# A change to a kernel

A Trainium2 kernel in Tile. Each change is traced through the code before it is run; then its result is given, and at the end why.

## The inputs

From the reference program:

~~~python
D_MODEL = 1024
BATCH = 1
SEQ = 256
DEPTH = 2
N_A_LAYERS = DEPTH // 2
N_B_LAYERS = DEPTH - N_A_LAYERS
A_HEADS = 8
A_HEAD_DIM = 128
A_WIDTH = A_HEADS * A_HEAD_DIM
A_CONV = 4
A_CHUNK = 64
B_HEADS = 16
B_GROUPS = 2
B_HPG = B_HEADS // B_GROUPS
B_HEAD_DIM = 64
B_WIDTH = B_HEADS * B_HEAD_DIM
N_BRANCH = 3
L_CMP = 32
CMP_STRIDE = 16
CMP_HIDDEN = 256
L_SLC = 64
N_SEL = 16
WINDOW = 512
Q_BLOCK = 64
NUM_BUCKETS = 32
MAX_DISTANCE = 128
EPS = 1e-6
NEG_INF = -1e30
SEL_BOOST = 1e9
CHUNK = 64
N_MIXERS = 2
N_SB_LAYERS = (DEPTH + 1) // 2
N_RG_LAYERS = DEPTH // 2
SB_HEADS = 16
SB_HEAD_DIM = D_MODEL // SB_HEADS
Q_BLOCK_2 = 128
RG_WIDTH = D_MODEL
RG_BLOCKS = 16
RG_BLOCK_DIM = RG_WIDTH // RG_BLOCKS
RG_CONV = 4
RG_C = 8.0
D_FF = 4 * D_MODEL
_drawn_inputs = setup_inputs
def setup_inputs(seed=0):
    out = dict(first_inputs(seed))
    for name, value in second_inputs(seed + 1).items():
        if name != "x":
            out[name + "_2"] = value
    return out
def setup_inputs(seed=0):
    import zlib
    import numpy as np
    out = dict(_drawn_inputs(seed))
    spreads = {}
    factors = {'rel_bias': 4.528,
     'ada_b': 2.994,
     'norm_g': 6.985,
     'a_onorm_g': 8.0,
     'kv_norm_g': 8.0,
     'cmp_pos_k': 8.0,
     'cmp_pos_v': 8.0,
     'cmp_k_w1': 4.197,
     'cmp_k_w2': 4.169,
     'norm_mix_2': 5.027,
     'norm_mlp_2': 3.659,
     'rg_conv_b_2': 5.342,
     'rg_b_a_2': 64.0,
     'rg_b_x_2': 49.05,
     'norm_final_2': 7.561}
    for name, (base, spread) in spreads.items():
        noise = np.random.default_rng([zlib.crc32(name.encode()), seed]).standard_normal(out[name].shape)
        drawn = base * np.exp(spread * noise) if base else spread * noise
        out[name] = __import__('jax').numpy.asarray(drawn.astype(out[name].dtype))
    for name, factor in factors.items():
        out[name] = (out[name] * factor).astype(out[name].dtype)
    return out
~~~

## The kernel

This version passes the check below. Parts that the changes do not touch are left out, as marked.

~~~python
import math
from contextlib import ExitStack
import numpy as np
import concourse.bass as bass
import concourse.tile as tile
from concourse import mybir
from concourse._compat import with_exitstack
F32 = mybir.dt.float32
F32R = mybir.dt.float32r
AF = mybir.ActivationFunctionType
OP = mybir.AluOpType
PSUM = bass.MemoryType.PSUM
DRAM = bass.MemoryType.DRAM
P = 128
T = 256
NB = 8
D = 1024
BIG = 1e30
EPS = 1e-6
NC = 15
_V = {}
def _vec_layout():
    at = 0
    for name, n in [
        ("ada_b0", 24), ("ada_b1", 24), ("norm_g0", 8), ("norm_g1", 8), ("kv_g", 8), ("final_g", 8),
        ("mix0", 8), ("mix1", 8), ("mlp0", 8), ("mlp1", 8), ("norm_final", 8), ("aconv", 96), ("rconv", 32),
        ("rconv_b", 8), ("rb_a", 8), ("rb_x", 8), ("lam", 8), ("onorm", 1), ("pos_k", 16), ("pos_v", 16),
        ("dt", 1), ("alog", 1),
    ]:
        _V[name] = (at, n)
        at += n
    return at
NV = _vec_layout()
_C = {}
def _const_layout():
    at = 0
    for name, n in [
        ("ident", 128), ("dmask", 128), ("lvl", 512), ("lv0", 32), ("bd32", 128), ("idp", 32), ("sel127", 128),
        ("flip", 128), ("rowmask", 1), ("sbmask", 384), ("lrev", 128),
    ]:
        _C[name] = (at, n)
        at += n
    return at
NCST = _const_layout()
def _consts():
    c = np.zeros((P, NCST), np.float32)
    def put(name, a):
        at, n = _C[name]
        c[:, at:at + n] = np.asarray(a, np.float32).reshape(P, n)
# ... lines 50 to 71 left out
def _bias_consts():
# ... lines 73 to 79 left out
    for k in range(384):
        if d[k] >= 0:
            c[b[k], k] = 1.0
        else:
            c[32:, k] = BIG
    return c
@with_exitstack
def block_kernel(ctx, tc, I, out, stop=None):
    nc = tc.nc
    pe, act, dve, pool, sync = nc.tensor, nc.scalar, nc.vector, nc.gpsimd, nc.sync
    cst = ctx.enter_context(tc.tile_pool(name="cst", bufs=1))
    wp = ctx.enter_context(tc.tile_pool(name="wp", bufs=4))
    xp = ctx.enter_context(tc.tile_pool(name="xp", bufs=2))
    sp = ctx.enter_context(tc.tile_pool(name="sp", bufs=2))
    psm = ctx.enter_context(tc.tile_pool(name="psm", bufs=2, space=PSUM))
    psd = ctx.enter_context(tc.tile_pool(name="psd", bufs=6, space=PSUM))
    dram = ctx.enter_context(tc.tile_pool(name="dram", bufs=1, space=DRAM))
    vec = cst.tile([P, NV], F32, name="vec")
    sync.dma_start(vec, I["vecs"])
    cc = cst.tile([P, NCST - 512], F32, name="cc")
    ones = cst.tile([P, P], F32, name="ones")
    pool.memset(ones, 1.0)
    def V(name, i=None):
        at, n = _V[name]
        return vec[:, at:at + n] if i is None else vec[:, at + i:at + i + 1]
    def C(name, a=0, n=None):
        at, m = _C[name]
        return cc[:, at + a:at + (m if n is None else a + n)]
    ident = C("ident")
    def bank():
        return psd.tile([P, 512], F32, name="bk")
    def load(name, u, p=None):
        raw = p.tile([P, D], F32, name="raw") if p else wp.tile([P, D], F32, name="raw", bufs=6)
        sync.dma_start(raw, I[name][u])
        return raw
    def split_w(raw_u, eng=None, p=wp):
        b = 4
        H = p.tile([P, 1024], F32R, name="wH", bufs=b)
        L = p.tile([P, 1024], F32R, name="wL", bufs=b)
        act.activation(H, raw_u, AF.Copy)
        (eng or dve).tensor_tensor(L, raw_u, H, OP.subtract)
        return H, L
    def units(name, us, on_pool=lambda u: False, ahead=1, raw=(), first=()):
        yield from first[:-ahead]
        q = list(first[-ahead:])
        for i, u in enumerate(us):
            q.append(split_w(raw[i] if i < len(raw) else load(name, u), pool if on_pool(u) else dve))
            if len(q) > ahead:
                yield q.pop(0)
        yield from q
    PE_ORDER = {mybir.EngineType.PE}
    early = []
    def ahead_of(name=None, us=()):
        if name:
            early.append([split_w(load(name, u), pool, wx) for u in us])
    clock = [0.0]
    queue = []
    def start(gen, wait=0.0):
        queue.append([clock[0] + wait, gen])
    def later(wait, cost, fn):
        def gen():
            fn()
            yield cost, None
        start(gen(), wait)
    def spend(cost):
        clock[0] += cost
        while queue:
            e = min(queue, key=lambda e: e[0])
            if e[0] > clock[0]:
                break
            cost, wait = next(e[1], (0.0, None))
            clock[0] += cost
            if wait is None:
                queue.remove(e)
            else:
                e[0] = clock[0] + wait
    def drain():
        while queue:
            spend(0.1)
    def proj(ps, W, X):
        for k in range(NB):
            proj_k(ps, W, X, k)
            spend(0.327)
    def proj_many(pss, Ws, X):
        for k in range(NB):
            for ps, W in zip(pss, Ws):
                proj_k(ps, W, X, k)
    def proj_k(ps, W, X, k, fresh=True, last=True):
        h, l = [w[:, k * P:(k + 1) * P] for w in W]
        xH, xL = X[0][k], X[1][k]
        pe.matmul(ps, h, xH, start=fresh and k == 0, stop=False)
        pe.matmul(ps, h, xL, start=False, stop=False)
        pe.matmul(ps, l, xH, start=False, stop=last and k == NB - 1)
    def split_x(x, k, g=None, tag="x"):
        H = xp.tile([P, T], F32R, name=f"{tag}H{k}")
        L = xp.tile([P, T], F32R, name=f"{tag}L{k}")
        if g is None:
            act.activation(H, x, AF.Copy)
            dve.tensor_tensor(L, x, H, OP.subtract)
        else:
            act.activation(H, x, AF.Copy, scale=g)
            dve.scalar_tensor_tensor(L, x, g, H, OP.mult, OP.subtract)
        return H, L
    def split_all(xs, g=None, tag="x"):
        r = [split_x(x, k, None if g is None else g(k), tag) for k, x in enumerate(xs)]
        return [a for a, _ in r], [b for _, b in r]
    def add_split(X, x, k, g=None):
        for a, b in zip(X, split_x(x, k, g)):
            a.append(b)
    def proj_t(ps, Ws, X, t, nk, n, u0=0, pin=False):
        for u, (H, L) in enumerate(Ws):
            for i in range(nk):
                k = (u0 + u) * nk + i
                h, l = H[:, i * n:(i + 1) * n], L[:, i * n:(i + 1) * n]
                s = slice(t * P, (t + 1) * P)
                first = pe.matmul(ps, X[0][k][:, s], h, start=(k == 0), stop=False)
                if pin and u + i == 0:
                    tc.keep_in_program_order(first)
                pe.matmul(ps, X[1][k][:, s], h, start=False, stop=False)
                pe.matmul(ps, X[0][k][:, s], l, start=False, stop=(k == NB - 1))
    class OutProj:
        def __init__(self, name, n=NB, on_pool=lambda u: False):
            self.u, self.n, self.k = units(name, range(n), on_pool), n, 0
            self.acc = None
        def step(self, y):
            if self.acc is None:
                self.acc = [p.tile([P, 512], F32, name=m).rearrange("p (a t) -> p a t", a=2)
                            for p, m in ((psm, "mm"), (psm, "mm"), (psd, "bk"), (psd, "bk"))]
            H, L = next(self.u)
            yH, yL = y
            end = self.k == self.n - 1
            for n in range(NB):
                o = self.acc[n // 2][:, n % 2, :]
                s = slice(n * P, (n + 1) * P)
                pe.matmul(o, H[:, s], yH, start=self.k == 0 and n % 2 == 0, stop=False)
                pe.matmul(o, H[:, s], yL, start=False, stop=False)
                pe.matmul(o, L[:, s], yH, start=False, stop=end and n % 2 == 1)
                spend(0.327)
            self.k += 1
        def out(self, n):
            return self.acc[n // 2][:, n % 2, :]
    def rsqrt(y, x, tag):
        n = int(np.prod(x.shape[1:]))
        t = sp.tile([P, 2, 16], F32, name=tag + "n")
        hx, t = t[:x.shape[0], 0, :n], t[:x.shape[0], 1, :n]
        if len(x.shape) == 3:
            hx, t = [v.rearrange("p (a b) -> p a b", a=x.shape[1]) for v in (hx, t)]
        i32 = mybir.dt.int32
# ... lines 228 to 230 left out
        for _ in range(3):
            if n <= 2:
# ... lines 233 to 235 left out
                for i in range(n):
                    c = slice(i, i + 1)
                    dve.scalar_tensor_tensor(y[:, c], t[:, c], 1.5, y[:, c], OP.add, OP.mult)
            else:
                dve.tensor_tensor(t, y, y, OP.mult)
                dve.tensor_tensor(t, t, hx, OP.mult)
                dve.scalar_tensor_tensor(y, t, 1.5, y, OP.add, OP.mult)
    def row_of(ps, col):
        return pe.transpose(ps, col.to_broadcast([P, P]), ident)
    class Stats:
        def __init__(self, n=1):
            self.ps = bank()[:, 0:2 * n].rearrange("p (t n) -> p t n", t=2)
            self.acc = []
        def square(self, x, k, g=1.0):
            s = xp.tile([P, T], F32, name=f"h{k}", bufs=1)
            act.activation(s, x, AF.Square, scale=g)
            if k:
                pool.tensor_tensor(self.acc[-1], self.acc[-1], s, OP.add)
            else:
                self.acc.append(s)
        def squares(self, xs, g=None):
            for k, x in enumerate(xs):
                self.square(x, k, g(k) if g else 1.0)
        def add(self, x, k):
            s = xp.tile([P, T], F32, name=f"h{k}", bufs=1)
            act.activation(s, x, AF.Square)
            for t in range(2):
                pe.matmul(self.ps[:, t, :], s[:, t * P:(t + 1) * P], ones[:, 0:1], start=k == 0 and t == 0, stop=k == NB - 1 and t == 1)
        def sums(self):
            for i, sq in enumerate(self.acc):
                for t in range(2):
                    pe.matmul(self.ps[:, t, i:i + 1], sq[:, t * P:(t + 1) * P], ones[:, 0:1], start=True, stop=True)
        def rstd_cols(self, tag):
            ms = sp.tile([P, 2], F32, name="ms")
            dve.tensor_scalar(ms, self.ps[:, :, 0], 1.0 / D, EPS, OP.mult, OP.add)
            rc = sp.tile([P, 2], F32, name=tag + "c")
            rsqrt(rc, ms, "ms")
            return rc
        def rstd(self, tag):
            rc = self.rstd_cols(tag)
            return rows_of(rc, tag), rc
    def rows_of(rc, tag):
        ps = psd.tile([P, T], F32, name="bk")
        for t in range(2):
            tc.keep_in_program_order(row_of(ps[:, t * P:(t + 1) * P], rc[:, t:t + 1]))
        r = sp.tile([P, T], F32, name=tag)
        act.activation(r, ps, AF.Copy)
        return r
    def lockstep(lanes, n=1):
        for _ in range(n):
            for l in list(lanes):
                if next(l, 1) == 1:
                    lanes.remove(l)
    def finish(xs):
        for k in range(NB):
            sync.dma_start(out[:, k, :], xs[k])
    def table(name):
        tc.keep_in_program_order(act.preload_act_table_set(name))
    table("natural_log_exp_and_others")
    crow = wp.tile([P, D], F32, name="raw", bufs=6)
    sync.dma_start(crow, I["c"].partition_broadcast(P))
    sil = cst.tile([P, D], F32, name="sil")
# ... lines 298 to 300 left out
    mods = [cst.tile([P, 24], F32, name=f"mod{l}") for l in range(2)]
    def ada(l, u, p=None):
        raw = load("ada", 24 * l + u, p)
        dve.tensor_tensor_reduce(out=raw, in0=raw, in1=sil, scale=1.0, scalar=V(f"ada_b{l}", u), op0=OP.mult, op1=OP.add,
                                 accum_out=mods[l][:, u:u + 1])
    def scale_(l, k):
        return mods[l][:, 2 * k:2 * k + 1]
    def shift_(l, k):
        return mods[l][:, 2 * k + 1:2 * k + 2]
    def gate_(l, k):
        return mods[l][:, 16 + k:17 + k]
    with ExitStack() as ph:
        ph.enter_context(tc.manual_schedule(engines={mybir.EngineType.PE, mybir.EngineType.SP}))
        dp = ph.enter_context(tc.tile_pool(name="dp", bufs=1))
        gs = dp.tile([P, NB], F32, name="gs")
        gb = dp.tile([P, NB], F32, name="gb")
        wba = dp.tile([P, NB, 64], F32, name="wba")
        with tc.tile_pool(name="ap", bufs=7) as ap:
            sync.dma_start(cc[:, 0:P], I["consts"][:, 0:P])
            x = []
            xa = xp.tile([P, NB, T], F32, name="r", bufs=1)
# ... lines 322 to 326 left out
            X = [], []
            for k in range(NB):
# ... lines 329 to 338 left out
                if k in (1, 2, 3):
                    for i in range(2):
                        u = len(w0)
                        w0.append(split_w(load("a_in", u), pool if i else dve, ap if u > 1 else wp))
                hk = xp.tile([P, T], F32, name=f"h{k}", bufs=1)
                pool.tensor_tensor(hk, x[k], rs, OP.mult)
                dve.scalar_tensor_tensor(gs[:, k:k + 1], scale_(0, k), 1.0, V("norm_g0", k), OP.add, OP.mult)
                act.activation(hk, hk, AF.Identity, bias=shift_(0, k), scale=gs[:, k:k + 1])
                add_split(X, hk, k)
                h.append(hk)
                if k == 3:
                    sync.dma_start(wba, I["w_ba"])
                for j in range(4) if k == 3 else [k] if k > 3 else []:
                    for i in range(6):
                        proj_k(ps0[i], w0[i], X, j, fresh=i % 2 == 0, last=i % 2 == 1)
                    pe.matmul(ba, wba[:, j, :], h[j], start=(j == 0), stop=(j == NB - 1))
            sync.dma_start(cc[:, P:], I["consts"][:, P:NCST - 512])
        order = list(range(24, 26)) + list(range(6, 24)) + list(range(26, 32))
        wu = units("a_in", order, on_pool=lambda u: True, raw=[load("a_in", u) for u in order[:6]])
        dq = ph.enter_context(tc.tile_pool(name="dq", bufs=2))
        coef = dp.tile([64, 1], F32, name="coef")
        lg = dp.tile([64, T], F32, name="lg")
        t1 = dp.tile([64, T], F32, name="lgt")
# ... lines 362 to 375 left out
        gcd = dram.tile([8, T], F32, name="gcd")
        sync.dma_start(gcd, lg[ar, :])
        E = dp.tile([P, 8, 2, P], F32, name="E")
        sync.dma_start(E, bass.AP(tensor=gcd[:].tensor, offset=gcd[:].offset, ap=[[0, P], [T, 8], [1, T]]))
        cb = dp.tile([P, 2, 64], F32, name="cb")
        gc = cb[:, :, 32:40]
        ngc = dp.tile([P, 2, 8], F32, name="ngc")
        eg = dp.tile([P, 8], F32, name="eg")
        egl = dp.tile([P, 8], F32, name="egl")
        fac = dp.tile([P, 2, 4, 2, 2], F32, name="fac")
        beta = dp.tile([P, 2, 8], F32, name="beta")
        pool.memset(fac, 128.0 ** -0.5)
        def decay():
            pcb = psd.tile([P, 2, 64], F32, name="bk")
# ... lines 390 to 398 left out
            pgl = psd.tile([P, 8], F32, name="bk")
# ... lines 400 to 404 left out
        awc = dp.tile([P, 96], F32, name="awc")
        dve.tensor_scalar(awc, V("aconv"), 0.5, None, OP.mult)
        ong = dp.tile([P, 1], F32, name="ong")
        dve.tensor_scalar(ong, V("onorm"), 0.5, None, OP.mult)
        qkv = {}
        oh = dp.tile([P, 4, 4], F32, name="oh")
        pool.memset(oh, 0.0)
        for i in range(4):
            pool.memset(oh[:, i, i:i + 1], 1.0)
        prow = {}
        def qkv_block(pr, i):
# ... lines 416 to 418 left out
            else:
                ps = psm.tile([P, T], F32, name="mm")
                proj(ps, next(wu), X)
            y = dq.tile([P, T], F32, name="cv", bufs=3)
            w = [awc[:, b + 24 * t:b + 24 * t + 1] for t in range(4)]
# ... lines 424 to 426 left out
            f = dq.tile([P, T], F32, name=f"qkv{i}", bufs=4 if i in (2, 3) else 2)
# ... lines 428 to 431 left out
            if i < 4:
                sq = dq.tile([P, T], F32, name="sq", bufs=3)
                act.activation(sq, f, AF.Square)
                def sums():
                    if i == 0:
                        prow[pr] = bank()
                    pe.matmul(prow[pr][0:4, 0:T], oh[:, i], sq, start=i == 0, stop=i == 3)
                    if i == 3:
                        start(prepare(pr, pr % 2), 0.5)
                later(4.5 if pr else 8.0, 0.43, sums)
        lv = C("lvl").rearrange("p (n b t) -> p n b t", n=4, b=4)
        bd32 = C("bd32").rearrange("p (b t) -> p b t", b=4)
        idp = C("idp")
        hc = [(h2, c) for h2 in range(2) for c in range(2)]
        def prepare(pr, lane):
# ... lines 447 to 449 left out
            col = dq.tile([P, 4, 2, 4], F32, name=f"col{lane}")
            rr, rf, xs = col[:, 0], col[:, 1], col[:, 2]
            nr = dq.tile([P, T], F32, name="sq", bufs=3)[0:4]
# ... lines 453 to 463 left out
            with tc.issue_after(last.ins):
                for d in hd:
                    pool.tensor_tensor(E[:, d], E[:, d], dm, OP.add)
                    for c in range(2):
                        act.activation(E[:, d, c], E[:, d, c], AF.Exp, bias=ngc[:, c, d:d + 1])
            yield 0.1, 3.5
            ma = dq.tile([P, 2, 2, 2, P], F32, name=f"ma{lane}")
            kq = dq.tile([P, 2, 2, 2, P], F32, name="kq", bufs=1)
# ... lines 472 to 481 left out
            rv = dq.tile([P, 2, 3, P], F32, name=f"rv{lane}")
# ... lines 483 to 498 left out
            q1 = dq.tile([P, 2, P], F32, name=f"q1{lane}")
# ... lines 500 to 503 left out
        def four(a):
            return a.unsqueeze(1).to_broadcast([P, 4, 32])
        def delta(pr, lane):
# ... lines 507 to 509 left out
            mb = dq.tile([P, 4, P], F32, name=f"mb{lane}", bufs=1)
            dve.tensor_tensor(mb, ma[:, :, :, 0, :].rearrange("p h c t -> p (h c) t"),
                              C("bd32").unsqueeze(1).to_broadcast([P, 4, P]), OP.mult)
            uc = dq.tile([P, 2, 4, 32], F32, name=f"qs{lane}", bufs=1)
# ... lines 514 to 520 left out
            for n in range(1, 5):
# ... lines 522 to 524 left out
                z = dq.tile([P, 4, 4, 32], F32, name=f"z{lane}", bufs=1)
# ... lines 526 to 535 left out
            pz = bank()[:, 0:P].rearrange("p (n t) -> p n t", n=4)
            for i, (h2, c) in enumerate(hc):
                for e, o in zip(ev, od):
                    pe.matmul(pz[o, i], ma[e, h2, c, 0, o], uc[e, 1, i], start=True, stop=True)
            z = dq.tile([P, 4, 64], F32, name=f"vn0{lane}", bufs=1)[:, :, 0:32]
            for o in od:
                act.activation(z[o], pz[o], AF.Copy)
            u = dq.tile([P, 4, P], F32, name=f"mb{lane}", bufs=1)
            ti = dq.tile([P, 4, 64], F32, name=f"S{lane}", bufs=1)[0:64]
# ... lines 545 to 558 left out
            pw = bank()[:, 0:T].rearrange("p (n t) -> p n t", n=4)
            for i, (h2, c) in enumerate(hc):
                pe.matmul(pw[64:128, i], ma[0:64, h2, c, 0, 64:128], ti[:, i], start=True, stop=True)
            w = dq.tile([P, 4, 64], F32, name=f"qs{lane}", bufs=1)
# ... lines 563 to 571 left out
            vn0 = dq.tile([P, 2, P], F32, name=f"vn0{lane}", bufs=1)
# ... lines 573 to 577 left out
            S = dq.tile([P, 2, P], F32, name=f"S{lane}", bufs=1)
# ... lines 579 to 585 left out
            r1 = dq.tile([P, 2, P], F32, name=f"z{lane}", bufs=1)
# ... lines 587 to 592 left out
            qs = dq.tile([P, 2, P], F32, name=f"qs{lane}", bufs=1)
# ... lines 594 to 599 left out
            vn1 = dq.tile([P, 2, P], F32, name=f"S{lane}", bufs=1)
# ... lines 601 to 607 left out
            o = dq.tile([P, 2, 3, P], F32, name=f"rv{lane}")[:, :, 0:2]
            ss = dq.tile([P, 2, 2, 2], F32, name=f"ss{lane}")
            act.activation(o[:, 0], po[:, 0], AF.Copy)
            dve.tensor_tensor(o[:, 1], po[:, 1], qs, OP.add)
            for c in range(2):
                for h2 in range(2):
                    act.activation(sp.tile([P, T], F32, name="sq")[:, 0:P], o[:, c, h2, :], AF.Square, accum_out=ss[:, 0, c, h2:h2 + 1])
# ... lines 615 to 626 left out
            oT = dq.tile([P, 2, T], F32, name=f"ma{lane}")
# ... lines 628 to 631 left out
        def z_block(hd):
            ps = psm.tile([P, T], F32, name="mm")
            proj(ps, next(wu), X)
            e = xp.tile([P, T], F32, name=f"h{hd}", bufs=1)
            act.activation(e, ps, AF.Tanh, scale=0.5)
            dve.scalar_tensor_tensor(e, e, 1.0, ps, OP.add, OP.mult)
            return e
        sz = []
        for pr in range(4):
            for i in range(6):
                qkv_block(pr, i)
                if pr == 0 and i < 2:
                    sz.append(z_block(i))
            if pr < 2:
                start(delta(pr, pr % 2))
        ys = []
        op = OutProj("a_out", on_pool=lambda u: True)
        def y_split():
            hd = len(ys)
            if hd < len(sz) and o_all[hd // 2] is not None:
                y = dq.tile([P, T], F32, name="cv", bufs=3)
                dve.tensor_tensor(y, o_all[hd // 2][:, hd % 2, :], sz[hd], OP.mult)
                ys.append(split_x(y, hd, ong))
        for hd in range(2, 8):
            sz.append(z_block(hd))
            y_split()
        for hd in range(8):
            while len(ys) <= hd:
                spend(0.1)
                y_split()
# ... lines 662 to 669 left out
        S = [], []
# ... lines 671 to 676 left out
    with ExitStack() as ph:
        np_ = ph.enter_context(tc.tile_pool(name="np", bufs=1))
        cs = ExitStack()
        cp = cs.enter_context(tc.tile_pool(name="cp", bufs=1))
        bc = cp.tile([48, 384], F32, name="bc")
        sync.dma_start(bc[0:32], I["bias_c"][0:32])
        rbm = cp.tile([16, 384], F32, name="rbm")
        sync.dma_start(rbm, I["bias_c"][32:48])
        rb = cp.tile([32, 16], F32, name="rb")
# ... lines 686 to 689 left out
        bd = dram.tile([16, 384], F32, name="bd")
        sync.dma_start(bd, rbm)
        Bn = np_.tile([P, 16, T], F32, name="Bn")
        for a in range(0, 16, 4):
            src = bd[a:a + 4, :]
            sync.dma_start(Bn[:, a:a + 4, :], bass.AP(tensor=src.tensor, offset=src.offset,
                                                      ap=[[1, P], [384, 4], [1, T]]))
        ku = units("kv_b", range(4), on_pool=lambda u: True)
        kps = [bank()[:, 0:T] for _ in range(4)]
        for i in (0, 2):
            proj_many(kps[i:i + 2], [next(ku), next(ku)], S)
            if i == 0:
                st.sums()
# ... lines 703 to 706 left out
        VV = np_.tile([P, 2, T], F32, name="VV")
        vu = list(units("kv_v", range(2), on_pool=lambda u: True))
        vps = [psm.tile([P, T], F32, name="mm") for _ in range(2)]
        rs, rc = st.rstd("rs")
        for t in range(2):
            proj_t(vps[t], vu, S, t, 4, T, pin=True)
        gs = np_.tile([P, NB], F32, name="gs")
        h = []
        X = [], []
        for k in range(NB):
            hk = xp.tile([P, T], F32, name=f"h{k}", bufs=1)
# ... lines 718 to 720 left out
            add_split(X, hk, k)
            h.append(hk)
        for t in range(2):
            act.activation(VV[:, t, :], vps[t], AF.Copy, scale=rc[:, t:t + 1])
        KK = cp.tile([P, 2, T], F32, name="KK")
# ... lines 726 to 728 left out
        def stack_k(x, name):
            H = [np_.tile(list(x.shape), F32R, name=f"{name}{g}") for g in range(2)]
            L = np_.tile(list(x.shape), F32R, name=f"{name}L")
            for g in range(2):
                act.activation(H[g][half[g]], x[half[g]], AF.Copy)
                act.activation(H[g][half[1 - g]], x[half[g]], AF.Copy)
                dve.tensor_tensor(L[half[g]], x[half[g]], H[g][half[g]], OP.subtract)
            return H, L
        def score(ps, q, g, k):
            pe.matmul(ps, q, k[0], start=True, stop=False)
            pe.matmul(ps, q[half[g]], k[1], start=False, stop=True)
        KH, KL = stack_k(KK, "KK")
        tk = [cp.tile([P, 2, T], F32, name=f"tk{i}") for i in range(2)]
        for i in range(2):
            for g in range(2):
                r = slice(64 * g, 64 * g + 64)
                dve.tensor_tensor(tk[i][0:64, g, :], kps[i][r], rs[r], OP.mult)
                dve.tensor_tensor(tk[i][64:128, g, 0:T - 1], kps[i][r, 1:], rs[r, 1:], OP.mult)
        kc = cp.tile([P, 16], F32, name="kc")
        pool.memset(kc, 0.0)
        vc = np_.tile([16, P], F32, name="vc")
        w2 = np_.tile([P, 2, 2, 64], F32, name="w2")
        sync.dma_start(w2, I["cmp_w2"])
        def compress(i):
            blk = cp.tile([P, 16, 2, 16], F32, name="blk", bufs=2)
            pool.memset(blk, 0.0)
            for g in range(2):
                tv = tk[i][:, g, :].rearrange("p (c i w) -> p i c w", i=8, w=2)
                for a in range(2):
                    pos = V("pos_v" if i else "pos_k")[:, 8 * a:8 * a + 8]
                    pool.tensor_tensor(blk[:, 8 * a:8 * a + 8, g, 0:NC], tv[:, :, a:a + NC, 0],
                                       pos.unsqueeze(2).to_broadcast([P, 8, NC]), OP.add)
            blk = blk.rearrange("p m g c -> p m (g c)")
            b2 = cp.tile([P, 16, 2, 32], F32R, name="b2", bufs=2)
            act.activation(b2[:, :, 0], blk, AF.Copy)
            dve.tensor_tensor(b2[:, :, 1], blk, b2[:, :, 0], OP.subtract)
            ps = bank()[0:64, 0:T]
            for u, (H, L) in enumerate(units("cmp_w1", range(4 * i, 4 * i + 4), on_pool=lambda u: u%2==0)):
                for m in range(4):
                    c = slice(m * T, m * T + T)
                    def high(**k):
                        pe.matmul(ps, b2[:, 4 * u + m].rearrange("p a c -> p (a c)"), H[:, c], **k)
                    if u + m == 0:
                        high(start=True, stop=False)
                    pe.matmul(ps[0:32], b2[:, 4 * u + m, 0], L[:, c], start=False, stop=False)
                    if u + m > 0:
                        high(start=False, stop=u + m == 6)
                yield 0.86, 3.0
            hd = cp.tile([32, T], F32, name="hd", bufs=2)
            act.activation(hd, ps[32:64], AF.Copy)
            dve.tensor_tensor(hd, hd, ps[0:32], OP.add)
            ht = cp.tile([32, T], F32, name="ht", bufs=2)
            act.activation(ht, hd, AF.Tanh, scale=0.5)
            dve.scalar_tensor_tensor(ht, ht, 1.0, hd, OP.add, OP.mult)
            yield 0.0, 2.2
            pht = bank().rearrange("p (a t) -> p a t", a=2)
            for hh in range(2):
                pe.transpose(pht[:, hh, 0:32], ht[:, hh * P:hh * P + P], ident[0:32, 0:32])
            hs = cp.tile([P, 2, 32], F32, name="hs", bufs=2)
            act.activation(hs, pht[:, :, 0:32], AF.Copy)
            yield 0.2, 0.6
            pc = bank()
            for g in range(2):
                for hh in range(2):
                    b = hs[:, hh, g * 16:g * 16 + NC]
                    if i == 0:
                        pe.matmul(pc[64 * g:64 * g + 64, 0:NC], w2[:, 0, hh, :], b, start=(hh == 0), stop=(hh == 1))
                    else:
                        pe.matmul(pc[0:NC, 64 * g:64 * g + 64], b, w2[:, 1, hh, :], start=(hh == 0), stop=(hh == 1))
            if i == 0:
                act.activation(kc[:, 0:NC], pc[:, 0:NC], AF.Copy, scale=0.5)
                kcs.extend(stack_k(kc, "kc"))
            else:
                act.activation(vc[0:NC], pc[0:NC, 0:P], AF.Copy, scale=0.5)
            yield 0.9, None
        wg = cp.tile([P, NB, 48], F32, name="wg")
        sync.dma_start(wg, I["w_gate"])
        G = np_.tile([P, 2, 3, 16], F32, name="G")
        def gates():
            pg = bank()
            for t in range(2):
                for k in range(NB):
                    pe.matmul(pg[:, 48 * t:48 * t + 48], h[k][:, t * P:(t + 1) * P], wg[:, k, :],
                              start=(k == 0), stop=(k == NB - 1))
            gr = cp.tile([P, 96], F32, name="gr")
            act.activation(gr, pg[:, 0:96], AF.Copy)
            yield 3.4, 0.6
            pg = bank()
            pe.matmul(pg[:, 0:96], C("flip"), gr, start=True, stop=True)
            act.activation(G.rearrange("p t b h -> p (t b h)"), pg[:, 0:96], AF.Tanh, scale=0.5)
            dve.tensor_scalar(G, G, 1.0, 0.25, OP.add, OP.mult)
            dve.tensor_scalar(G[:, 0, 0, :], G[:, 0, 0, :], C("rowmask"), None, OP.mult)
            yield 0.2, None
        kcs = []
        seq = [0, 1, 2, 3]
        for j in range(NB):
            seq.extend(range(8 + 3 * j, 11 + 3 * j))
            if j < 4:
                seq.append(4 + j)
        bu = units("b_in", seq, ahead=1, on_pool=lambda u: False)
        q = []
        def query():
            j = len(q)
            ps = psm.tile([P, T], F32, name="mm")
            proj(ps, next(bu), X)
            qj = [np_.tile([P, T], F32R, name=f"q{j}{g}") for g in range(2)]
            for g in range(2):
                a, b, c = [v.rearrange("p (t x) -> p t x", t=2) for v in (qj[g][half[g]], qj[g][half[1 - g]], ps[half[g]])]
                act.activation(a, c[:, :, ::-1], AF.Copy, scale=-0.125)
                dve.scalar_tensor_tensor(b, c[:, :, ::-1], -0.125, a, OP.mult, OP.subtract)
            q.append(qj)
        ph.enter_context(tc.manual_schedule(engines=PE_ORDER))
        start(compress(0), 2.0)
        for j in range(4):
            query()
            if j == 1:
                start(compress(1), 2.0)
            if j == 2:
                start(gates(), 0.0)
        drain()
        cs.close()
        nq = ph.enter_context(tc.tile_pool(name="nq", bufs=2))
        y_all = [None] * NB
        flip = C("flip")
        def heads(j):
            N0 = nq.tile([P, 2, 288], F32, name="N0")
            N1 = nq.tile([P, 2, 512], F32, name="N1")
            st = nq.tile([P, 2, 2, 2, 3], F32, name="st")
            mn, sm = st[:, 0], st[:, 1]
            Pv = []
            for g in range(2):
                hd = 8 * g + j
# ... lines 861 to 866 left out
                B = Bn[:, hd, :]
# ... lines 868 to 872 left out
                ]
                Pv.append(pv)
                for t in range(2):
                    for b in range(3):
# ... lines 877 to 886 left out
            for g in range(2):
                for t in range(2):
                    for b in range(3):
                        n = Pv[g][t][b][0]
                        (dve if t else pool).tensor_scalar(n, n, sm[:, g, t, b:b + 1], None, OP.mult)
            yield 1.1, 9
            pts = []
            for g in range(2):
                pt = nq.tile([P, 2, 384], F32, name="pt")
                pc_ = nq.tile([16, T], F32, name="pc")
                for b in range(2):
# ... lines 898 to 903 left out
                    if b == 0:
                        act.activation(pt[:, b, :], tb[:, 0:384], AF.Copy)
                    else:
                        dve.tensor_copy(pt[:, b, :], tb[:, 0:384])
                    act.activation(pc_[0:n, b * P:b * P + P], tb[0:n, 384:512], AF.Copy)
                pts.append((pt, pc_))
                yield 0.9, 0.8
            oA, oB = bank().rearrange("p (a t) -> p a t", a=2), bank()
            for g in range(2):
                r = slice(64 * g, 64 * g + 64)
                pt, pc_ = pts[g]
                for b in range(2):
                    v0, v1 = VV[:, 0, b * P + 64 * g:b * P + 64 * g + 64], VV[:, 1, b * P + 64 * g:b * P + 64 * g + 64]
                    pe.matmul(oA[r, b, 0:P], v0, pt[:, b, 0:P], start=True, stop=True)
                    pe.matmul(oA[r, b, P:T], v0, pt[:, b, P:T], start=True, stop=False)
                    pe.matmul(oA[r, b, P:T], v1, pt[:, b, T:], start=False, stop=True)
                pe.matmul(oB[r, 0:P], vc[0:7, r], pc_[0:7, 0:P], start=True, stop=True)
                pe.matmul(oB[r, P:T], vc[0:NC, r], pc_[0:NC, P:T], start=True, stop=True)
                if g == 0:
                    yield 1.1, 0.6
            y = nq.tile([P, T], F32, name="y")
            t1 = nq.tile([P, T], F32, name="yt")
            dve.tensor_tensor(y, oA[:, 0, :], sz[j][1], OP.mult)
            dve.tensor_tensor(t1, oA[:, 1, :], sz[j][2], OP.mult)
            pool.tensor_tensor(y, y, t1, OP.add)
            dve.tensor_tensor(t1, oB[:, 0:T], sz[j][0], OP.mult)
            pool.tensor_tensor(y, y, t1, OP.add)
            y_all[j] = split_x(y, j)
            yield 1.1, None
        sz = []
        for j in range(NB):
            start(heads(j))
            zz = []
            for b in range(3):
                ps = psm.tile([P, T], F32, name="mm")
                proj(ps, next(bu), X)
                e = nq.tile([P, T], F32, name=f"sz{b}")
                act.activation(e, ps, AF.Tanh, scale=0.5)
                dve.scalar_tensor_tensor(e, e, 1.0, ps, OP.add, OP.mult)
                zz.append(e)
                if b == 2:
                    sz.append(zz)
            if j < 4:
                query()
            ada(1, 16 + j)
        op = OutProj("b_out")
        while op.k < 8:
            while y_all[op.k] is None:
                spend(0.1)
            op.step(y_all[op.k])
        drain()
        st = Stats(2)
        fg = np_.tile([P, NB], F32, name="fg")
        dve.tensor_tensor(fg, V("final_g"), V("mix0"), OP.mult)
        S = [], []
        for k in range(NB):
            dve.scalar_tensor_tensor(x[k], op.out(k), gate_(1, k), x[k], OP.mult, OP.add)
            add_split(S, x[k], k, fg[:, k:k + 1])
            st.square(x[k], k)
        st.squares(x, lambda k: V("final_g", k))
    if stop == "B":
        return finish(x)
    wx = ctx.enter_context(tc.tile_pool(name="wx", bufs=4))
    with ExitStack() as ph:
        np_ = ph.enter_context(tc.tile_pool(name="bp", bufs=1))
        nq = ph.enter_context(tc.tile_pool(name="bq", bufs=2))
        cm = np_.tile([P, 512], F32, name="cm")
        sync.dma_start(cm, I["consts"][:, NCST - 512:])
        sbmask, lrev = cm[:, 0:384], cm[:, 384:]
        VV = np_.tile([P, 2, D], F32, name="VV")
        vps = []
        for c in range(2):
            ps = [bank() if c else psm.tile([P, 512], F32, name="mm") for _ in range(2)]
            for u, W in enumerate(units("sb_v", range(4 * c, 4 * c + 4))):
                for t in range(2):
                    proj_t(ps[t], [W], S, t, 2, 512, u)
            vps.append(ps)
            if c == 0:
                st.sums()
        nn = sp.tile([P, 4, 2], F32, name="nn")
# ... lines 984 to 999 left out
        y_all = [None] * NB
        su = units("sb_qk", range(16))
        table("natural_log_exp_and_others")
        sp8 = cst.tile([P, 2, NB], F32, name="sp8")
# ... lines 1004 to 1009 left out
        def sb_heads(j, q, k):
            zm = nq.tile([P, 2, 384], F32, name="zm")
            sf = nq.tile([P, 2, 384], F32, name="sf")
# ... lines 1013 to 1024 left out
            for g in range(2):
                rb_ = bank()
                pe.matmul(rb_[:, 0:384], lrev, sf[:, g, :], start=True, stop=False)
                pe.matmul(rb_[:, P:T], ones, sf[:, g, T:], start=False, stop=True)
                dve.tensor_tensor(zm[:, g, :], zm[:, g, :], rb_[:, 0:384], OP.subtract)
            act.activation(zm, zm, AF.Exp)
            yield
            ob = bank()
            for g in range(2):
# ... lines 1034 to 1036 left out
                pe.matmul(ob[r, 0:P], v0, zm[:, g, 0:P], start=True, stop=True)
                pe.matmul(ob[r, P:T], v0, zm[:, g, P:T], start=True, stop=False)
                pe.matmul(ob[r, P:T], v1, zm[:, g, T:], start=False, stop=True)
            y_all[j] = split_x(ob[:, 0:T], j)
        lanes = []
        for j in range(NB):
            qk = []
            for i in range(2):
                ps = psm.tile([P, T], F32, name="mm")
                proj(ps, next(su), S)
                f = nq.tile([P, T], F32, name=f"qk{i}", bufs=3)
                dve.scalar_tensor_tensor(f, ps, 1.0 if i else 0.125, rs, OP.mult, OP.mult)
                qk.append(f)
                lockstep(lanes, 1)
            lanes.append(sb_heads(j, *qk))
        ahead_of("mlp1_0", range(4))
        op = OutProj("sb_o")
# ... lines 1054 to 1060 left out
        S = [], []
# ... lines 1062 to 1067 left out
    def mlp(l, S, st, g_next, *then):
        nf = 32
        with tc.tile_pool(name=f"mp{l}", bufs=2) as mp, tc.manual_schedule(engines=PE_ORDER):
            w1u = units(f"mlp1_{l}", range(4, nf), first=early.pop())
            ps = [bank()[:, 0:T] for _ in range(3)]
            proj_many(ps, [next(w1u) for _ in range(3)], S)
            st.sums()
            rc = st.rstd_cols("rs")
            ps.append(bank()[:, 0:T])
            proj(ps[3], next(w1u), S)
            r = rows_of(rc, "rs")
            op = OutProj(f"mlp2_{l}", nf)
            us = []
            def square(ps):
                re = mp.tile([P, T], F32, name="re")
                u = mp.tile([P, T], F32, name="u")
                dve.tensor_tensor(re, ps, r, OP.mult)
                dve.scalar_tensor_tensor(u, re, 0.0, re, OP.max, OP.mult)
                uH = mp.tile([P, T], F32R, name="uH", bufs=6)
                uL = mp.tile([P, T], F32R, name="uL", bufs=6)
                act.activation(uH, u, AF.Copy)
                dve.tensor_tensor(uL, u, uH, OP.subtract)
                us.append((uH, uL))
            for f in range(4, nf):
                p = bank()[:, 0:T]
                proj(p, next(w1u), S)
                if f == 4:
                    for q in ps:
                        square(q)
                op.step(us.pop(0))
                square(p)
                if f == nf - 6:
                    ahead_of(*then)
            for u in us:
                op.step(u)
            st = Stats()
            S = [], []
            for k in range(NB):
                dve.tensor_tensor(x[k], op.out(k), x[k], OP.add)
                if g_next:
                    add_split(S, x[k], k, V(g_next, k))
                else:
                    st.add(x[k], k)
            if g_next:
# ... lines 1112 to 1116 left out
    with ExitStack() as ph:
        np_ = ph.enter_context(tc.tile_pool(name="rp", bufs=1))
        nq = ph.enter_context(tc.tile_pool(name="rq", bufs=2))
        bdw = [np_.tile([P, NB, P], F32, name=f"bd{i}") for i in range(2)]
        for i in range(2):
            sync.dma_start(bdw[i], I["rg_bd"][i])
        hb = np_.tile([P, 2, NB], F32, name="hb")
        dve.tensor_scalar(hb[:, 0], V("rb_a"), 0.5, None, OP.mult)
        dve.tensor_scalar(hb[:, 1], V("rb_x"), 0.5, None, OP.mult)
        ph.enter_context(tc.manual_schedule(engines=PE_ORDER))
        ru = units("rg_in", list(range(9, 16, 2)) + list(range(0, 16, 2)), on_pool=lambda u: u != 9, first=early.pop())
        first = [bank()[:, 0:T] for _ in range(3)]
        proj_many(first, [next(ru) for _ in range(3)], S)
        st.sums()
        rc = st.rstd_cols("rs")
        first.append(bank()[:, 0:T])
        proj(first[3], next(ru), S)
        rs = rows_of(rc, "rs")
        bt, y_all = [None] * NB, [None] * NB
        def evacuate(ps):
            xr = nq.tile([P, T], F32, name="xr", bufs=6)
            dve.tensor_tensor(xr, ps, rs, OP.mult)
            return xr
        def recurrent(k, xr, wait):
            at = _V["rconv"][0] + k
            w = [vec[:, at + 8 * t:at + 8 * t + 1] for t in range(4)]
            xc = nq.tile([P, T], F32, name="xc", bufs=4)
# ... lines 1144 to 1146 left out
            def gates():
                pr = bank().rearrange("p (a t) -> p a t", a=2)
                ri = nq.tile([P, 2, T], F32, name="ri")
                for a in range(2):
                    pe.matmul(pr[:, a, :], bdw[a][:, k, :], xc, start=True, stop=True)
                for a in range(2):
                    act.activation(ri[:, a, :], pr[:, a, :], AF.Tanh, bias=hb[:, a, k:k + 1], scale=0.5)
                wv = nq.tile([P, T], F32, name="wv")
                a_ = np_.tile([P, T], F32, name=f"a{k}")
                dve.tensor_scalar(wv, ri[:, 0, :], 1.0, sp8[:, 1, k:k + 1], OP.add, OP.mult)
                act.activation(a_, wv, AF.Exp, scale=-1.0)
                act.activation(wv, wv, AF.Tanh)
                m_ = np_.tile([P, T], F32, name=f"m{k}")
                last[0] = act.activation(m_, a_, AF.Square)
                dve.scalar_tensor_tensor(m_, m_, 1.0, wv, OP.add, OP.mult)
                b_ = np_.tile([P, T], F32, name=f"b{k}")
                dve.scalar_tensor_tensor(b_, ri[:, 1, :], 1.0, xc, OP.add, OP.mult)
                bt[k] = a_, m_, b_
            later(wait, 0.87, gates)
        def scan(k):
            a_, m_, b_ = bt[k]
            with tc.issue_after(last[0].ins):
                last[0] = act.activation(m_, m_, AF.Sqrt, scale=0.0625)
            dve.tensor_tensor(b_, b_, m_, OP.mult)
            dve.tensor_tensor_scan(b_, a_, b_, 0.0, OP.mult, OP.add)
        def gelu(k, u):
            t1 = nq.tile([P, T], F32, name="t1")
            act.activation(t1, u, AF.Square)
            dve.tensor_scalar(t1, t1, 0.044715, 1.0, OP.mult, OP.add)
            dve.tensor_tensor(t1, t1, u, OP.mult)
            with tc.issue_after(last[0].ins):
                act.activation(t1, t1, AF.Tanh, scale=math.sqrt(2.0 / math.pi))
            dve.scalar_tensor_tensor(u, t1, 1.0, u, OP.add, OP.mult)
            b_ = bt[k][2]
            dve.tensor_tensor(u, b_, u, OP.mult)
            y_all[k] = split_x(u, k)
        last = [None]
        xrs = [evacuate(p) for p in first]
        for k in range(4, NB):
            ps = psm.tile([P, T], F32, name="mm")
            proj(ps, next(ru), S)
            xrs.append(evacuate(ps))
            for i in (2 * k - 8, 2 * k - 7):
                recurrent(i, xrs[i], 4.5)
        ahead_of("mlp1_1", range(4))
        us = []
        op = OutProj("rg_o")
        for k in range(NB):
            ps = psm.tile([P, T], F32, name="mm")
            proj(ps, next(ru), S)
            us.append(evacuate(ps))
            if k == 3:
                drain()
                for i in range(NB):
                    scan(i)
                for i in range(k):
                    gelu(i, us[i])
            if k >= 3:
                gelu(k, us[k])
        for k in range(NB):
            op.step(y_all[k])
        st = Stats()
        S = [], []
# ... lines 1210 to 1221 left out
    for k in range(NB):
        (pool if k in (3, 7) else dve).tensor_tensor(x[k], x[k], rs, OP.mult)
    for k in range(0, NB, 2):
        (act if k % 4 else sync).dma_start(out[:, k:k + 2, :], xa[:, k:k + 2, :])
def _pack_b(w):
    k, n = w.shape
    return w.reshape(k // P, P, n // P, P).transpose(2, 1, 0, 3).reshape(n // P, P, k)
def _fm(v):
    return np.asarray(v).reshape(-1, P).T
def pack(inp):
    g = {k: np.asarray(v) for k, v in inp.items()}
    A = {}
    A["x"] = g["x"][0].T.reshape(NB, P, T).transpose(1, 0, 2)
    vecs = np.zeros((P, NV), np.float32)
    def put(name, a):
        at, n = _V[name]
        vecs[:a.shape[0], at:at + n] = a
    for l in range(2):
        put(f"ada_b{l}", _fm(g["ada_b"][l])[:, [x for k in range(NB) for x in (8 + k, k)] + list(range(16, 24))])
        put(f"norm_g{l}", _fm(g["norm_g"][l]))
        put(f"mix{l}", _fm(g["norm_mix_2"][l]))
# ... lines 1243 to 1263 left out
    A["bias_c"] = _bias_consts()
    order = [x for k in range(NB) for x in (8 + k, k)] + list(range(16, 24))
    cols = np.concatenate([np.arange(P * x, P * x + P) for x in order])
    A["ada"] = g["ada_w"][:, :, cols].transpose(0, 2, 1).reshape(48, P, D)
# ... lines 1268 to 1277 left out
    def pack_t(w, kb):
        n = D // kb
        w = w.reshape(NB // kb, kb, P, w.shape[1] // n, n).transpose(3, 0, 2, 1, 4)
        return w.reshape(-1, P, D)
    w = g["kv_w"]
    col = lambda i: w[:, i * P:(i + 1) * P]
    A["kv_b"] = _pack_b(np.concatenate([col(0), col(1), col(2), col(4)], 1))
    A["kv_v"] = pack_t(np.concatenate([col(3), col(5)], 1), 4)
# ... lines 1286 to 1293 left out
    blk = lambda i, j: qz[i][:, j * P:(j + 1) * P]
# ... lines 1295 to 1305 left out
        for hd in range(16):
# ... lines 1307 to 1314 left out
def kernel(**inputs):
    import concourse.bacc as bacc
    from concourse.bass_utils import run_bass_kernel_spmd
    arrays = pack(inputs)
    nc = bacc.Bacc("TRN2", target_bir_lowering=False, num_devices=1)
    I = {k: nc.dram_tensor(k, a.shape, mybir.dt.from_np(a.dtype), kind="ExternalInput").ap() for k, a in arrays.items()}
    out = nc.dram_tensor("out", (P, NB, T), F32, kind="ExternalOutput").ap()
    with tile.TileContext(nc, schedule_with_timeline_sim=True) as tc:
        block_kernel(tc, I, out)
    r = run_bass_kernel_spmd(nc, [arrays], core_ids=[0])
    y = r.results[0]["out"]
    return np.ascontiguousarray(y.transpose(1, 0, 2).reshape(D, T).T).reshape(1, T, D)
~~~

## The check

Each version is built for the chip and then run in the instruction-level simulator with its race detector on. The run must end, and the outputs must be finite and agree with the reference within bounds. A version can fail by a data race, a semaphore race, a deadlock, NaN or inf, wrong values, a read of memory that it has not written, or a refusal by the build. The simulator fills memory that was never written with NaN and refuses most reads of bytes that still belong to an earlier tile. Tile gives a tile its slot at its first write; tiles of one tag take their slots in the order in which the code first writes them, while other ready work may be reordered; a deadlock over slots is found when the kernel is built.

## Change 1, to the kernel above

~~~diff
--- before.py
+++ after.py
@@ -112,18 +112,17 @@
         raw = p.tile([P, D], F32, name="raw") if p else wp.tile([P, D], F32, name="raw", bufs=6)
         sync.dma_start(raw, I[name][u])
         return raw
-    def split_w(raw_u, eng=None, p=wp):
-        b = 4
+    def split_w(raw_u, eng=None, p=wp, b=4):
         H = p.tile([P, 1024], F32R, name="wH", bufs=b)
         L = p.tile([P, 1024], F32R, name="wL", bufs=b)
         act.activation(H, raw_u, AF.Copy)
         (eng or dve).tensor_tensor(L, raw_u, H, OP.subtract)
         return H, L
-    def units(name, us, on_pool=lambda u: False, ahead=1, raw=(), first=()):
+    def units(name, us, on_pool=lambda u: False, ahead=1, raw=(), first=(), **k):
         yield from first[:-ahead]
         q = list(first[-ahead:])
         for i, u in enumerate(us):
-            q.append(split_w(raw[i] if i < len(raw) else load(name, u), pool if on_pool(u) else dve))
+            q.append(split_w(raw[i] if i < len(raw) else load(name, u), pool if on_pool(u) else dve, **k))
             if len(q) > ahead:
                 yield q.pop(0)
         yield from q
@@ -750,7 +749,7 @@
         w2 = np_.tile([P, 2, 2, 64], F32, name="w2")
         sync.dma_start(w2, I["cmp_w2"])
         def compress(i):
-            blk = cp.tile([P, 16, 2, 16], F32, name="blk", bufs=2)
+            blk = cp.tile([P, 16, 2, 16], F32, name="blk")
             pool.memset(blk, 0.0)
             for g in range(2):
                 tv = tk[i][:, g, :].rearrange("p (c i w) -> p i c w", i=8, w=2)
@@ -759,11 +758,11 @@
                     pool.tensor_tensor(blk[:, 8 * a:8 * a + 8, g, 0:NC], tv[:, :, a:a + NC, 0],
                                        pos.unsqueeze(2).to_broadcast([P, 8, NC]), OP.add)
             blk = blk.rearrange("p m g c -> p m (g c)")
-            b2 = cp.tile([P, 16, 2, 32], F32R, name="b2", bufs=2)
+            b2 = cp.tile([P, 16, 2, 32], F32R, name=f"b2")
             act.activation(b2[:, :, 0], blk, AF.Copy)
             dve.tensor_tensor(b2[:, :, 1], blk, b2[:, :, 0], OP.subtract)
             ps = bank()[0:64, 0:T]
-            for u, (H, L) in enumerate(units("cmp_w1", range(4 * i, 4 * i + 4), on_pool=lambda u: u%2==0)):
+            for u, (H, L) in enumerate(units("cmp_w1", range(4 * i, 4 * i + 4), on_pool=lambda u: u%2==0, ahead=2, p=cp, b=3)):
                 for m in range(4):
                     c = slice(m * T, m * T + T)
                     def high(**k):
@@ -773,18 +772,18 @@
                     pe.matmul(ps[0:32], b2[:, 4 * u + m, 0], L[:, c], start=False, stop=False)
                     if u + m > 0:
                         high(start=False, stop=u + m == 6)
-                yield 0.86, 3.0
-            hd = cp.tile([32, T], F32, name="hd", bufs=2)
+                yield 0.86, 2.0
+            hd = cp.tile([32, T], F32, name="hd")
             act.activation(hd, ps[32:64], AF.Copy)
             dve.tensor_tensor(hd, hd, ps[0:32], OP.add)
-            ht = cp.tile([32, T], F32, name="ht", bufs=2)
+            ht = cp.tile([32, T], F32, name="ht")
             act.activation(ht, hd, AF.Tanh, scale=0.5)
             dve.scalar_tensor_tensor(ht, ht, 1.0, hd, OP.add, OP.mult)
             yield 0.0, 2.2
             pht = bank().rearrange("p (a t) -> p a t", a=2)
             for hh in range(2):
                 pe.transpose(pht[:, hh, 0:32], ht[:, hh * P:hh * P + P], ident[0:32, 0:32])
-            hs = cp.tile([P, 2, 32], F32, name="hs", bufs=2)
+            hs = cp.tile([P, 2, 32], F32, name="hs")
             act.activation(hs, pht[:, :, 0:32], AF.Copy)
             yield 0.2, 0.6
             pc = bank()
@@ -820,12 +819,12 @@
             dve.tensor_scalar(G[:, 0, 0, :], G[:, 0, 0, :], C("rowmask"), None, OP.mult)
             yield 0.2, None
         kcs = []
-        seq = [0, 1, 2, 3]
+        seq = list(range(5))
         for j in range(NB):
             seq.extend(range(8 + 3 * j, 11 + 3 * j))
-            if j < 4:
-                seq.append(4 + j)
-        bu = units("b_in", seq, ahead=1, on_pool=lambda u: False)
+            if j < 3:
+                seq.append(5 + j)
+        bu = units("b_in", seq, ahead=2, on_pool=lambda u: False)
         q = []
         def query():
             j = len(q)
@@ -838,11 +837,11 @@
                 dve.scalar_tensor_tensor(b, c[:, :, ::-1], -0.125, a, OP.mult, OP.subtract)
             q.append(qj)
         ph.enter_context(tc.manual_schedule(engines=PE_ORDER))
-        start(compress(0), 2.0)
-        for j in range(4):
+        start(compress(0), 2)
+        for j in range(5):
             query()
             if j == 1:
-                start(compress(1), 2.0)
+                start(compress(1))
             if j == 2:
                 start(gates(), 0.0)
         drain()
@@ -943,7 +942,7 @@
                 zz.append(e)
                 if b == 2:
                     sz.append(zz)
-            if j < 4:
+            if j < 3:
                 query()
             ada(1, 16 + j)
         op = OutProj("b_out")
~~~

### Trace

1. The diff, in its order.
- `split_w` takes `b=4` as a parameter; `units` takes `**k` and passes it on. The defaults leave tags `wH`/`wL` in `wp` at 4 slots.
- `blk`: `bufs=2` is dropped, so it uses the default of pool `cp`.
- `b2`: `bufs=2` is dropped; the name is still the constant string `b2`.
- The `cmp_w1` units now use `ahead=2, p=cp, b=3`: new tags `wH`, `wL` in `cp`.
- The wait between units in `compress` is 2.0, was 3.0.
- `hd`, `ht`, `hs` lose `bufs=2`.
- `seq` begins with 0..4 and `5 + j` follows for j < 3; `ahead=2` for `b_in`.
- Five queries come before `drain()`, and three in the later loop.
- `start(compress(1))` loses its wait of 2.0.

2. Do the keywords reach the right place? `units(..., p=cp, b=3)` puts `{p, b}` into `k`, and `split_w(raw, eng, **k)` receives both. `eng` is positional, so nothing is given twice. The other callers pass no extra keyword. `yield from first[:-ahead]` with an empty `first` gives nothing. The inner `def high(**k)` in `compress` is a separate name. This closes.

3. Does the order of `bu` match its consumers? The new `seq` is 0,1,2,3,4, then 8,9,10,5, 11,12,13,6, 14,15,16,7, then 17 and on. Five `query()` calls take 0..4. In the loop, j=0 takes 8,9,10 and then the query takes 5; j=1 ends with 6 and j=2 with 7. j=3 takes 17,18,19 and no query. Eight queries in all, with the weights in order. `heads(j)` needs q[j]; j=4 is ready early, and q[5] is appended at j=0. The values stay consistent.

4. Does `ahead=2` for `b_in` exhaust `wp`? At the first `next`, units 0,1,2 are split and 0 is handed out. At the second, unit 3 is split. At most three are live, plus one retiring, against 4 slots. The fifth tile waits for the matmuls of the first, which come earlier on the PE. It closes.

5. Space: `cp` gains 3 × 4096 × 2 = 24576 bytes. It loses 2048 (`blk`), 4096 (`b2`), 1024, 1024 and 256. The printed sums per partition are:
- `cst`: 1260 + 4868 + 512 + 4096 + 192 + 64 = 10992.
- `wp`: 24576 + 32768 = 57344.
- `xp`: 32768 + 8192 + 8192 = 49152.
- `sp`: about 4448.
- `np_`: 16384 + 2048 + 32 + 6144 + 192 + 512 + 1024 + 384 + 16384 + 32 = 43136.
- `cp`: 1536 + 1536 + 64 + 2048 + 4096 + 64 + 2048 + 4096 + 1024 + 1024 + 256 + 1536 + 384 + 24576 = 44288.

The total is 209360. The Trainium skill's SBUF page gives about 208 KiB usable, so about 3,500 remain. Left-out lines could add small tiles, so a refusal is possible but not shown.

6. When do the two `compress` generators run? Set the clock to 0 at `start(compress(0), 2)`, taking the queue as empty there. Each `query()` calls `proj`, which spends 0.327 eight times.
- Query 0: the seventh spend reaches 2.289 ≥ 2, so compress(0) runs to its first yield: unit 0. The clock becomes 3.149 and the next turn is at 5.149. The query ends at 3.476.
- Query 1: the sixth spend reaches 5.438, so compress(0) does unit 1. The clock becomes 6.298 and the next turn is at 8.298. The query ends at 6.952.
- j == 1: `start(compress(1))` queues it at 6.952.
- Query 2: the first spend reaches 7.279. The minimum is compress(1) at 6.952, so it runs to its first yield. The clock becomes 8.139 and its next turn is at 10.139. compress(0) at 8.298 is not yet due.
- The next spend, 8.466, runs compress(0) unit 2. Unit 3 of compress(0) follows later still.

The program order on the PE is therefore: c0 unit 0, c0 unit 1, c1 unit 0, c0 unit 2, and later c0 unit 3.

7. Do the `wH`/`wL` slots in `cp` survive this order? c0's first turn splits tiles 0,1,2 and its second splits tile 3 into the slot of tile 0, whose matmuls are behind it. c1's first turn splits tiles 4,5,6. Tile 4 takes the slot of tile 1, released by c0 unit 1, which precedes c1 unit 0. Tile 5 waits for c0 unit 2, but c1 unit 0 reads only tile 4. Its own matmul does not depend on tile 5, so these tags alone close no cycle.

8. `blk` with one slot: c0's `blk` is last read by the `act.activation(b2[:, :, 0], blk, ...)` and the `subtract` on `dve`. Neither depends on c0's later matmuls. c1's `pool.memset(blk, 0.0)` simply follows them, so this is only a delay.

9. `b2` with one slot: `cp` is made with `tile_pool(name="cp", bufs=1)`, and `name=f"b2"` carries no `i`. So c0 and c1 share one slot. Who still reads c0's `b2` when c1 wants it?
- In c0 the matmuls read `b2[:, 4 * u + m]` for every u, up to u=3, m=3, i.e. index 15. The tile is released only after unit 3.
- c1's first write is `act.activation(b2[:, :, 0], blk, AF.Copy)`, which must wait for that release.
- c1 unit 0 reads `b2` in `high(start=True, stop=False)`, so it waits for that write.

10. Could the PE pass c1 unit 0 and do c0 units 2 and 3 first? `ph.enter_context(tc.manual_schedule(engines=PE_ORDER))` stands just before `start(compress(0), 2)`, with `PE_ORDER = {mybir.EngineType.PE}`. The tensor engine thus keeps the code's order, and by step 6 c1 unit 0 stands before c0 units 2 and 3. The cycle: c1 unit 0 → c1's `b2` write → release of c0's `b2` → c0 unit 3 → c1 unit 0 ahead of it on the PE. No schedule of the other engines breaks it. In the version before, two `b2` slots let c1 write while c0 was still reading.

11. The remaining single slots: `hd`, `ht` and `hs` of c0 are written after c0 unit 3 and read within c0's next turns. c1 reaches them later than c0 by order of turns, so they add no cycle of their own. `gates` uses its own tags, and its `bank()` use is unchanged.

12. Weighing: the `b2` cycle follows from printed lines, and the margin is wide, since c1 starts while c0 has done only two of four units. A small shift of the clock would not move it past unit 3. A space refusal is the rival, with about 3,500 bytes of slack before left-out tiles. The forecast is a deadlock over the slot of `b2`, found when the kernel is built.

Verdict before the run: it deadlocks (chance of passing: 4 in 100).

### Result

The version deadlocked.

~~~text
DeadlockException: Deadlock detected!
Tile b2_3508 (needed by I-3509, InstActivation from kernel.py::762) is waiting for a slot of tag 'b2' (without tag= or offset=, a tile's tag is its name) of pool 'cp' (bufs=1); all of that tag's slots are held by b2_3402.
Tile wH_3520 (needed by I-3522, InstActivation from kernel.py::118) is waiting for a slot of tag 'wH' (without tag= or offset=, a tile's tag is its name) of pool 'cp' (bufs=3); all of that tag's slots are held by wH_3420, wH_3468, wH_3514.
Tile wH_3686 (needed by I-3688, InstActivation from kernel.py::118) is waiting for a slot of tag 'wH' (without tag= or offset=, a tile's tag is its name) of pool 'wp' (bufs=4); all of that tag's slots are held by wH_3371, wH_3444, wH_3495, wH_3598.
Tile raw_3888 (needed by I-3889, InstDMACopy from kernel.py::113) is waiting for a slot of tag 'raw' (without tag= or offset=, a tile's tag is its name) of pool 'wp' (bufs=6); all of that tag's slots are held by raw_3518, raw_3524, raw_3558, raw_3684, raw_3757, raw_3854.
If the tiles on a line above must be live at the same time, raise bufs= for their tag or give some of them another tag.
  line 1321, in kernel: with tile.TileContext(nc, schedule_with_timeline_sim=True) as tc:
~~~

## Trying a fix

Steps 9 and 10 found it: the message's b2_3508, at line 762, is compress(1)'s tile, and b2_3402 is compress(0)'s, in the only slot. The wH and raw lines follow from that stall. With the early `start(compress(1))` kept, two `b2` slots are needed; by step 5 their space must come from other tags.

~~~diff
--- before.py
+++ after.py
@@ -750,5 +750,5 @@
         sync.dma_start(w2, I["cmp_w2"])
         def compress(i):
-            blk = cp.tile([P, 16, 2, 16], F32, name="blk")
+            blk = cp.tile([P, 16, 2, 16], F32, name="KK")
             pool.memset(blk, 0.0)
             for g in range(2):
@@ -759,5 +759,5 @@
                                        pos.unsqueeze(2).to_broadcast([P, 8, NC]), OP.add)
             blk = blk.rearrange("p m g c -> p m (g c)")
-            b2 = cp.tile([P, 16, 2, 32], F32R, name=f"b2")
+            b2 = cp.tile([P, 16, 2, 32], F32R, name="b2", bufs=2)
             act.activation(b2[:, :, 0], blk, AF.Copy)
             dve.tensor_tensor(b2[:, :, 1], blk, b2[:, :, 0], OP.subtract)
@@ -801,5 +801,5 @@
                 act.activation(vc[0:NC], pc[0:NC, 0:P], AF.Copy, scale=0.5)
             yield 0.9, None
-        wg = cp.tile([P, NB, 48], F32, name="wg")
+        wg = cp.tile([P, NB, 48], F32, name="rbm")
         sync.dma_start(wg, I["w_gate"])
         G = np_.tile([P, 2, 3, 16], F32, name="G")
~~~

The second b2 slot breaks the cycle. Weight tiles stay ordered: compress(1) unit 1 follows compress(0) unit 2, and its unit 2 follows compress(0) unit 3. Another b2 costs 4096 bytes; blk in KK's finished slot and wg in rbm's return 2048 and 1536, giving 209872 and about 3,000 spare. Left-out tiles or a left-out late read of KK or rbm are the remaining risks, and both look small. Chance of passing: 85 in 100.

The patched version passed the check.

The run confirms that two `b2` slots cure the fault, with the early `start(compress(1))` kept; the patched version was not run on a chip. The patch gives up the single `b2` slot, and the writes of `blk` and `wg` now wait for the last reads of `KK` and `rbm`. No run tested whether that sharing was needed. A longer wait at `start(compress(1))` could also remove the cycle, at the cost of overlap.

## Why change 1 failed

The rule is the message's: a tile gets no slot while earlier tiles hold all of its tag's slots. The edge that closes the cycle comes from the code, since `PE_ORDER` pins the matmuls and the message names none. Before the change, `bufs=2` on `b2` protected the overlap of the two generators.

On a chip. The build stops while the instructions are being ordered, so no program exists and nothing reaches a chip.

The trace in hindsight. Steps 9 and 10 decided it, on the order found in step 6. Step 6 took the queue as empty at the start, which left-out lines could alter; the held tiles fit its order. The space doubt of steps 5 and 12 is settled: the patched version comes to 209872 bytes by the same count, more than the 209360 of step 5, and passes. Step 11 holds as well: the patched version keeps one slot each for `hd`, `ht` and `hs` under the early start.

To carry over. When a tag shared by two interleaved generators loses a slot, list in program order on the pinned engine the last read of the first tile and the first read of the second; if the second's comes first, one slot deadlocks.
